# A change to a kernel

A Trainium2 kernel in Tile. Each change is traced through the code before it is run; then its result is given, and at the end why.

## The inputs

From the reference program:

~~~python
D_MODEL = 1024
BATCH = 1
SEQ = 1024
DEPTH = 1
DEC_BATCH = 8
DEC_SEQ = 4
PAST_LEN = 1024
PAGE_SIZE = 128
CHUNK = 128
A_GROUPS = 4
A_GROUP_DIM = 128
A_WIDTH = A_GROUPS * A_GROUP_DIM
HEAD_DIM = 64
KV_HEADS = 4
DIL_PAIRS = ((128, 1), (512, 4), (2048, 16))
N_DIL = len(DIL_PAIRS)
Q_HEADS = N_DIL * KV_HEADS
Q_W = Q_HEADS * HEAD_DIM
KV_W = KV_HEADS * HEAD_DIM
BAND = 128
MAX_WINDOW = 2048
C_WIDTH = 512
CONV_W = 3
D_FF = -(-(8 * D_MODEL) // (3 * 256)) * 256
EPS = 1e-6
SPLIT_SIZES = (A_WIDTH, A_WIDTH, Q_W, KV_W, KV_W, C_WIDTH, C_WIDTH, C_WIDTH, D_MODEL, D_MODEL, D_MODEL)
SPLIT_IDX = tuple(sum(SPLIT_SIZES[:i + 1]) for i in range(len(SPLIT_SIZES) - 1))
IN_W = sum(SPLIT_SIZES)
kernel_name = 'hybrid_gated_gmlp_dilated_conv_decoder_step'
_drawn_inputs = setup_inputs
def setup_inputs(seed: int = 0) -> dict:
    key = jax.random.key(seed)
    ks = jax.random.split(key, 24)
    f32 = jnp.float32
    def nrm(i, shape, scale):
        return jax.random.normal(ks[i], shape, f32) * scale
    win = min(MAX_WINDOW, PAST_LEN)
    return {
        'x_prompt': nrm(0, (BATCH, SEQ, D_MODEL), 1.0),
        'x_sample': nrm(1, (DEC_BATCH, DEC_SEQ, D_MODEL), 1.0),
        'cache_k_win': nrm(2, (DEPTH, DEC_BATCH, win, KV_HEADS, HEAD_DIM), 1.0),
        'cache_v_win': nrm(3, (DEPTH, DEC_BATCH, win, KV_HEADS, HEAD_DIM), 1.0),
        'state_conv': nrm(4, (DEPTH, DEC_BATCH, CONV_W - 1, C_WIDTH), 1.0),
        'g_pre_mix': 1.0 + nrm(5, (DEPTH, D_MODEL), 0.02),
        'g_post_mix': 1.0 + nrm(6, (DEPTH, D_MODEL), 0.02),
        'g_pre_ffn': 1.0 + nrm(7, (DEPTH, D_MODEL), 0.02),
        'g_post_ffn': 1.0 + nrm(8, (DEPTH, D_MODEL), 0.02),
        'w_in': nrm(9, (DEPTH, D_MODEL, IN_W), D_MODEL ** -0.5),
        'a_ln_g': 1.0 + nrm(10, (DEPTH, A_WIDTH), 0.02),
        'a_ln_b': nrm(11, (DEPTH, A_WIDTH), 0.02),
        'a_ws': nrm(12, (DEPTH, A_GROUPS, CHUNK, CHUNK), CHUNK ** -0.5),
        'a_bs': 1.0 + nrm(13, (DEPTH, A_GROUPS, CHUNK), 0.02),
        'c_conv_w': nrm(14, (DEPTH, CONV_W, C_WIDTH), CONV_W ** -0.5),
        'c_conv_b': nrm(15, (DEPTH, C_WIDTH), 0.02),
        'w_br_a': nrm(16, (DEPTH, A_WIDTH, D_MODEL), A_WIDTH ** -0.5),
        'w_br_b': nrm(17, (DEPTH, KV_W, D_MODEL), KV_W ** -0.5),
        'w_br_c': nrm(18, (DEPTH, C_WIDTH, D_MODEL), C_WIDTH ** -0.5),
        'b_gate': nrm(19, (DEPTH, 3 * D_MODEL), 0.02),
        'w_o': nrm(20, (DEPTH, D_MODEL, D_MODEL), D_MODEL ** -0.5),
        'w_ff_gate': nrm(21, (DEPTH, D_MODEL, D_FF), D_MODEL ** -0.5),
        'w_ff_up': nrm(22, (DEPTH, D_MODEL, D_FF), D_MODEL ** -0.5),
        'w_ff_down': nrm(23, (DEPTH, D_FF, D_MODEL), D_FF ** -0.5),
    }
def setup_inputs(seed=0):
    import zlib
    import numpy as np
    out = dict(_drawn_inputs(seed))
    spreads = {}
    factors = {'g_post_mix': 3.324,
     'g_pre_ffn': 3.443,
     'g_post_ffn': 56.138,
     'a_ln_g': 19.941,
     'a_ln_b': 20.26,
     'a_bs': 6.192,
     'c_conv_b': 4.378,
     'b_gate': 8.0}
    for name, (base, spread) in spreads.items():
        noise = np.random.default_rng([zlib.crc32(name.encode()), seed]).standard_normal(out[name].shape)
        drawn = base * np.exp(spread * noise) if base else spread * noise
        out[name] = jnp.asarray(drawn.astype(out[name].dtype))
    for name, factor in factors.items():
        out[name] = (out[name] * factor).astype(out[name].dtype)
    return out
~~~

## The kernel

This version passes the check below. Parts that the changes do not touch are left out, as marked.

~~~python
from contextlib import ExitStack, nullcontext
from itertools import chain
import concourse.bass as bass
import concourse.tile as tile
from concourse import mybir
from concourse._compat import with_exitstack
F32 = mybir.dt.float32
F32R = mybir.dt.float32r
AF = mybir.ActivationFunctionType
ALU = mybir.AluOpType
AX = mybir.AxisListType
P = 128
D = 1024
KD = D // P
TP = 1024
TS = 32
T = TP + TS
NB = 3
BW = T // NB
# ... lines 20 to 25 stand in the diff
FF = 2816
NF = FF // P
DIL = (1, 4, 16)
EPS = 1e-6
NEG = -1.0e30
REFETCH = 4
NKS = 672
SLOPES = [[2.0 ** (-8.0 * (g * NKV + h + 1) / 12.0) * DIL[g] for h in range(NKV)] for g in range(3)]
U_K, U_UA, U_Q, U_C, U_G = 0, 2, 6, 12, 24
U_BA, U_BC, U_BB = 48, 52, 56
U_O, U_FF = 58, 66
N_UNITS = U_FF + 3 * NF
def _unit_order():
    n = [(u, False) for u in range(U_G)]
    n[U_UA + 1] = (U_UA + 1, True)
    for br, u0 in enumerate((U_BA, U_BC)):
        for j in range(KD):
            n.append((U_G + br * 8 + j, False))
            if j % 2 == 0:
# ... lines 45 to 66 stand in the diff
        serial[0] += 1
# ... lines 68 to 73 stand in the diff
        if tag is None:
# ... lines 75 to 80 stand in the diff
            fill(t, src)
        return t
# ... lines 83 to 99 stand in the diff
        raw = wp.tile([P, 1024], F32, tag="wr", name=nm("wr"), bufs=3)
        pace[0] = nc.sync.dma_start(out=raw, in_=i["w"][n])
        return raw
    def fill(out, in_):
        with tc.issue_after(pace[0].ins):
            nc.sync.dma_start(out=out, in_=in_)
# ... lines 106 to 112 stand in the diff
        split(raw, hi, lo, nc.gpsimd if U_O <= n < U_O + KD and not spare else None)
        return hi, lo
    def ahead(n):
        while len(ready) < n and fetched[0] < len(order):
            m, spare = order[fetched[0]]
            ready.append((m, fetch(m, spare)))
            fetched[0] += 1
    def unit(n, more=1):
        ahead(1 + more)
        m, halves = ready.pop(0)
        assert m == n, (m, n)
        return halves
    def bs(b):
        return slice(b * BW, (b + 1) * BW)
    ones = const("ones", [P, P])
    nc.vector.memset(ones, 1.0)
# ... lines 129 to 138 stand in the diff
        t = tmp("tb")[:, :w]
# ... lines 140 to 152 stand in the diff
            out = small([P, LW], "rstd", 1)[:, :w]
        nc.vector.transpose(out, t)
        return out
    vecs = const("vecs", [P, 72])
    nc.sync.dma_start(out=vecs, in_=i["vecs"])
    G_PM, G_QM, G_PF, G_QF, V_BG, V_CW, V_CB = 0, 8, 16, 24, 32, 56, 68
    def vec(off):
        return vecs[:, off : off + 1]
    h_hi = [U(F32R) for _ in range(KD)]
    h_lo = [U(F32R) for _ in range(KD)]
    def load_blk(src, parts=1, ts=None):
        ts = ts or [U() for _ in range(3)]
        for q in range(3):
            n = min(3, KD - 3 * q)
            step = n if parts == 1 else 1
            for c in range(0, n, step):
                nc.sync.dma_start(
                    out=ts[q][:, c * BW : (c + step) * BW], in_=src[:, 3 * q + c : 3 * q + c + step, :]
                )
        return ts
    def blk(ts, k):
        return ts[k // 3][:, (k % 3) * BW : (k % 3 + 1) * BW]
    def first_sums(xt):
        sums = []
        for q in range(2):
            ssum = small([P, LW], "ssum", 3)[:, :BW]
            for k in range(4 * q, 4 * q + 4):
                sq = ssum if k % 4 == 0 else tmp()[:, :BW]
                nc.scalar.activation(sq, blk(xt, k), AF.Square)
                if k % 4:
                    nc.vector.tensor_add(ssum, ssum, sq)
            sums.append(ssum)
        return sums
    def proj(w, b, ps):
        for k in range(KD):
            c = slice(k * P, (k + 1) * P)
            mm3(
                ps[:, :BW],
                (w[0][:, c], w[1][:, c]),
                (h_hi[k][:, bs(b)], h_lo[k][:, bs(b)]),
                k == 0,
                k == KD - 1,
# ... lines 195 to 203 stand in the diff
            return f(*args)
    def scale_in(b, xt, k0, k1):
        for k in range(k0, k1):
            x, hi, lo = blk(xt, k), h_hi[k][:, bs(b)], h_lo[k][:, bs(b)]
            with tc.issue_after(after[0]):
                last = nc.scalar.activation(hi, x, AF.Copy, scale=vec(G_PM + k))
            after[0] = last.ins
            nc.vector.scalar_tensor_tensor(
                out=lo, in0=x, scalar=vec(G_PM + k), in1=hi.bitcast(F32), op0=ALU.mult, op1=ALU.subtract
            )
    def rows_norm(b, xt):
        rstd(*then(first_sums, xt), out=rb[:, bs(b)], soon=False)
    xts = [[U() for _ in range(3)] for _ in range(NB)]
    claim(*xts[1], *xts[2])
    raw = [wp.tile([P, 1024], F32, tag="wr", name=nm("wr"), bufs=3)]
    for k in range(KD):
        if k % 4 == 0:
            cs = slice(k * P, (k + 4) * P)
            nc.sync.dma_start(out=raw[0][:, cs], in_=i["w"][U_K][:, cs])
        nc.sync.dma_start(out=blk(xts[0], k), in_=i["xT"][0][:, k, :])
    raw += [load(U_K + 1), load(U_UA)]
    w4 = [[wp.tile([P, 1024], F32R, tag=t, name=nm(t), bufs=3) for t in ("wh", "wl")]]
    for k in range(0, KD, 4):
        cs = slice(k * P, (k + 4) * P)
        then(split, raw[0][:, cs], w4[0][0][:, cs], w4[0][1][:, cs])
        scale_in(0, xts[0], k, k + 4)
    for q, (m, spare) in enumerate(order[1:4]):
        w4.append(then(fetch, m, spare, raw[q + 1] if q < 2 else None))
    fetched[0] = 4
    for b in (1, 2):
        load_blk(i["xT"][b], KD, xts[b])
    for b in range(NB):
# ... lines 236 to 243 left out
        for f in range(4):
            dst = (kT[f] if f < 2 else uT[f - 2])[:, bs(b)]
# ... lines 246 to 251 left out
    def wv_half(c):
        wv = []
        for k2 in range(KD // 2):
            raw = wp.tile([P, 1024], F32, tag="wr", name=nm("wr"), bufs=3)
            nc.sync.dma_start(out=raw[:, : 2 * HV], in_=i["wv"][c, k2])
            hi, lo = U(F32R), U(F32R)
# ... lines 258 to 261 left out
    hs = wp.tile([P, 1024], F32R, tag="wh", name=nm("wh"), bufs=3)
# ... lines 263 to 284 left out
    ps = psum("t")
# ... lines 286 to 384 left out
        for half in range(2):
# ... lines 386 to 395 left out
        ps = psum("s")
# ... lines 397 to 408 left out
    def regroup(dst, ps, g, b):
        d, n0, n = DIL[g], b * BW, PB[b]
# ... lines 411 to 439 left out
    for g in range(3):
# ... lines 441 to 468 left out
        for hp in range(2):
# ... lines 470 to 473 left out
            bias = U()[:, :512].rearrange("p (h k) -> p h k", h=2)
            fill(bias, i["bias"][f].rearrange("p (h k) -> p h k", h=2))
            ot = U(F32, TP)
            claim(ot)
            oT[g][hp] = ot
            po, late = [None], []
            def values(n, nk, pT):
                if n % 4 == 0:
                    po[0] = psum("o")
                for c in range(nk):
                    kb = n - nk + 1 + c
                    for h in range(2):
                        hd = (hp * 2 + h) * 64
                        at = (h * nk + c) * P
                        nc.tensor.matmul(
# ... lines 489 to 492 left out
                            stop=c == nk - 1,
                        )
                if n % 4 == 3:
                    nc.scalar.copy(ot[:, (n // 4) * 512 : (n // 4 + 1) * 512], po[0])
            for n in range(8):
                two = n > 0 if g == 0 else (n % 2 == 1 if g == 1 else False)
                nk = 2 if two else 1
                c0 = 0 if (two or g == 2) else P
# ... lines 501 to 507 stand in the diff
                    ps = pss[h][:, (n % 2) * 256 : (n % 2) * 256 + nk * P]
                    nc.tensor.matmul(
                        ps,
                        qT[hs_, n * P : (n + 1) * P],
                        kg[hp][hs_, k0 : k0 + nk * P],
# ... lines 513 to 515 left out
                    nc.vector.tensor_tensor_reduce(
                        out=pt[:, h, : nk * P],
                        in0=ps,
                        in1=bias[:, h, c0 : c0 + nk * P],
                        scale=1.0,
                        scalar=-3.0e38,
                        op0=ALU.add,
# ... lines 523 to 525 left out
                nc.vector.tensor_scalar(
                    out=nmax, in0=stg[:, n, hp * 2 : hp * 2 + 2], scalar1=-1.0, scalar2=None, op0=ALU.mult
                )
                for h in range(2):
                    sc = pt[:, h, : nk * P]
                    nc.scalar.activation(
# ... lines 532 to 534 left out
                        bias=nmax[:, h : h + 1],
                        accum_out=stg[:, n, 4 + hp * 2 + h : 5 + hp * 2 + h],
                    )
                tp = psum("t")
                for h in range(2):
                    for c in range(nk):
                        at = (h * nk + c) * P
                        last = nc.tensor.transpose(tp[:, at : at + P], pt[:, h, c * P : (c + 1) * P], ident)
                pT = tmp("tb")
                nc.vector.tensor_copy(pT[:, : 2 * nk * P], tp[:, : 2 * nk * P])
                late.append((n, nk, pT))
                if n % 2 and n > 1:
                    with tc.issue_after(last.ins):
                        for _ in range(2):
# ... lines 549 to 557 left out
                nc.scalar.dma_start(out=sd[k], in_=sv[:, :, k, :])
        else:
            sd = st_dram[:, 2, :].rearrange("(p i r) e -> r p i e", i=8, r=2)
            for r in range(2):
# ... lines 562 to 568 stand in the diff
        hp, bg = se // 2, se % 2
        msk = U()
        fill(msk[:, :NKS], i["maskS"][se])
        kv = [U() for _ in range(5)]
# ... lines 573 to 576 left out
        for _ in range(3):
            yield
        pa, pb = psum("s"), psum("s")
        for j in range(4):
            b = bg * 4 + j
            qb = qs[:, hp, b, :]
            r = slice(32 * j, 32 * j + 32)
# ... lines 584 to 587 left out
        m0 = small([P, 1], "m0")
        m = stS[:, 0, se : se + 1]
        nc.vector.tensor_tensor_reduce(
            out=s[:, :512], in0=pa, in1=msk[:, :512], scale=1.0, scalar=-3.0e38,
            op0=ALU.add, op1=ALU.max, accum_out=m0,
        )
        nc.vector.tensor_tensor_reduce(
            out=s[:, 512:NKS], in0=pb[:, :160], in1=msk[:, 512:NKS], scale=1.0, scalar=m0,
            op0=ALU.add, op1=ALU.max, accum_out=m,
        )
        nm_ = small([P, 1], "nms")
        nc.vector.tensor_scalar(out=nm_, in0=m, scalar1=-1.0, scalar2=None, op0=ALU.mult)
        nc.scalar.activation(
            s[:, :NKS], s[:, :NKS], AF.Exp, bias=nm_, accum_out=stS[:, 1, se : se + 1]
        )
        yield
        pT = U()
        tp = psum("t")
# ... lines 606 to 608 left out
        tp = psum("t")
# ... lines 610 to 613 left out
        yield
        po = psum("o")
        for j in range(4):
            r = slice(32 * j, 32 * j + 32)
# ... lines 618 to 623 left out
                )
            nc.tensor.matmul(
                po[r, :P], pT[:TS, 640 + 32 * j : 640 + 32 * j + 32], v_smp[:, hp * P : (hp + 1) * P],
                start=False, stop=True,
# ... lines 628 to 637 stand in the diff
            xs.append((hi, lo))
        return xs
    def mix_groups():
        sel_raw = U()[:12, : 6 * P]
# ... lines 642 to 646 left out
        yield
        mg = [stn[:, :, g, 0:4] for g in range(3)]
# ... lines 649 to 652 left out
        nc.vector.tensor_tensor(out=mx, in0=mg[0], in1=mg[1], op=ALU.max)
        nc.vector.tensor_tensor(out=mx, in0=mx, in1=mg[2], op=ALU.max)
        for g in range(3):
            nc.vector.tensor_tensor(out=rw[:, :, g * 4 : g * 4 + 4], in0=mg[g], in1=mx, op=ALU.subtract)
        nc.scalar.activation(rw, rw, AF.Exp)
        for g in range(3):
            dst = den if g == 0 else dtmp
            nc.vector.tensor_tensor(out=dst, in0=rw[:, :, g * 4 : g * 4 + 4], in1=dn[g], op=ALU.mult)
            if g:
                nc.vector.tensor_add(den, den, dtmp)
        nc.vector.reciprocal(den, den)
        for g in range(3):
            s = rw[:, :, g * 4 : g * 4 + 4]
            nc.vector.tensor_tensor(out=s, in0=s, in1=den, op=ALU.mult)
        yield
        yield
        rT = U(F32R, TP)[:12], U(F32R, TP)[:12]
        for half in range(2):
            tp = psum("t")
            for n in range(4):
                nc.tensor.transpose(tp[:12, n * P : (n + 1) * P], rw[:, half * 4 + n, :], ident)
            cols = slice(half * 512, (half + 1) * 512)
            split(tp[:12], rT[0][:, cols], rT[1][:, cols])
        yield
        ob = [U(), U()]
        for hp in range(2):
            for g in range(3):
                for half in range(2):
                    ps = psum("s")
                    for q in range(2):
                        nc.tensor.matmul(
                            ps,
                            sel12[:, (g * 2 + hp) * P : (g * 2 + hp + 1) * P],
                            rT[q][:, half * 512 : (half + 1) * 512],
# ... lines 687 to 690 left out
                    n0 = half * 512 // d
                    src = oT[g][hp].rearrange("p (c a) -> p a c", c=d)[:, n0 : n0 + 512 // d, :]
                    psv = ps.rearrange("p (a c) -> p a c", c=d)
                    dst = ob[hp][:, half * 512 : (half + 1) * 512]
# ... lines 695 to 701 stand in the diff
                        nc.vector.tensor_add(dst, dst, t5)
                yield
            nc.scalar.dma_start(out=outs[4 + hp][:, :TP], in_=ob[hp][:, :TP])
    def sample_sum():
        tp = psum("t")
        nc.tensor.transpose(tp[:4, :P], stS[:, 0, :], ident)
        nc.tensor.transpose(tp[:4, P : 2 * P], stS[:, 1, :], ident)
        sT = tmp()[:4, : 2 * P]
# ... lines 710 to 712 left out
        yield
        mxs = small([4, 4, 8], "mxs", 1)
        nc.vector.tensor_tensor(out=mxs, in0=mv4[:, :, 0, :], in1=mv4[:, :, 1, :], op=ALU.max)
        nc.vector.tensor_tensor(out=mxs, in0=mxs, in1=mv4[:, :, 2, :], op=ALU.max)
        ws = tmp()[:4, :P]
        nc.vector.memset(ws, 0.0)
        wv4 = ws.rearrange("p (j g x) -> p j g x", j=4, x=8)
        for g in range(3):
            nc.vector.tensor_tensor(out=wv4[:, :, g, :], in0=mv4[:, :, g, :], in1=mxs, op=ALU.subtract)
        nc.scalar.activation(ws, ws, AF.Exp)
        dsum = small([4, 4, 8], "dsum", 1)
        dt2 = small([4, 4, 8], "dt2", 1)
        for g in range(3):
            dst = dsum if g == 0 else dt2
            nc.vector.tensor_tensor(out=dst, in0=wv4[:, :, g, :], in1=dv4[:, :, g, :], op=ALU.mult)
            if g:
                nc.vector.tensor_add(dsum, dsum, dt2)
        nc.vector.reciprocal(dsum, dsum)
        for g in range(3):
            nc.vector.tensor_tensor(out=wv4[:, :, g, :], in0=wv4[:, :, g, :], in1=dsum, op=ALU.mult)
        yield
        tp = psum("t")
        nc.tensor.transpose(tp[:, :4], ws, ident[:4, :4])
        rS = small([P, 4], "rS", 1)
        nc.vector.tensor_copy(rS, tp[:, :4])
        for hp in range(2):
            yield
            ps = psum("t")
            for bg in range(2):
                se = hp * 2 + bg
                nc.vector.scalar_tensor_tensor(
                    out=oS[:, se, :], in0=oS[:, se, :], scalar=rS[:, se : se + 1], in1=hmask, op0=ALU.mult, op1=ALU.mult
                )
                nc.tensor.matmul(ps[:, bg * 16 : bg * 16 + 16], oS[:, se, :], selS, start=True, stop=True)
            obs = small([P, TS], "obs")
            nc.scalar.copy(obs, ps[:, :TS])
# ... lines 749 to 751 left out
    def conv(f, z, yb):
        nc.vector.tensor_mul(z, z, rb)
        zs = small([P, 8, 6], "zs")
        nc.vector.tensor_copy(zs[:, :, 0:2], cst[:, f])
        nc.vector.tensor_copy(zs[:, :, 2:6], z[:, TP:].rearrange("p (b t) -> p b t", t=4))
# ... lines 757 to 763 stand in the diff
            out=y[:, :TP], in0=z[:, :TP], scalar1=cw[2], scalar2=cb_, op0=ALU.mult, op1=ALU.add
        )
        ys = y[:, TP:].rearrange("p (b t) -> p b t", t=4)
        nc.vector.tensor_scalar(
            out=ys, in0=zs[:, :, 2:6], scalar1=cw[2], scalar2=cb_, op0=ALU.mult, op1=ALU.add
        )
        for s in (1, 2):
            nc.vector.scalar_tensor_tensor(
                out=y[:, s:TP], in0=z[:, : TP - s], scalar=cw[2 - s], in1=y[:, s:TP], op0=ALU.mult, op1=ALU.add
            )
            nc.vector.scalar_tensor_tensor(
                out=ys, in0=zs[:, :, 2 - s : 6 - s], scalar=cw[2 - s], in1=ys, op0=ALU.mult, op1=ALU.add
            )
            yield
# ... lines 778 to 781 left out
        yield
    attn = chain(mix_groups(), *(sample_set(se) for se in range(4)), sample_sum())
    taps = iter(())
    def tick():
        next(taps, None)
        next(attn, None)
    for f in range(4):
        z, yb = U(), U()
        for q, dst in enumerate((z, yb)):
            w = unit(U_C + 3 * f + q)
            for b in range(NB):
                ps = psum("mm")
                proj(w, b, ps)
# ... lines 795 to 801 stand in the diff
            proj(w, b, ps)
# ... lines 803 to 809 stand in the diff
        s = sig[:, bs(b)]
# ... lines 811 to 833 stand in the diff
        xs = branch_in(o0, 4) if br else xs_a
        for j in range(KD):
# ... lines 836 to 1013 stand in the diff
            a, x = acc[f][:, ts], x1[f][:, ts]
            nc.vector.scalar_tensor_tensor(
                out=a, in0=a, scalar=vec(G_QF + f), in1=r, op0=ALU.mult, op1=ALU.mult
            )
            (nc.vector if b == NB - 1 and f % 3 else nc.gpsimd).tensor_add(x, x, a)
            nc.sync.dma_start(out=o["yT"][:, f, ts], in_=x)
    sums = []
    for b, ts in enumerate(LB):
        w = ts.stop - ts.start
        before, sums = sums, [small([P, LW], "ssum", 3)[:, :w]]
        for f in range(KD):
            ps = ff_down(prev, ws, f, ts)
            a = acc[f][:, ts]
            last = nc.vector.tensor_tensor(out=a, in0=ps, in1=a, op=ALU.add)
            sq = tmp()[:, :w] if f else sums[0]
            nc.scalar.activation(sq, a, AF.Square)
            if f > 5 and b == NB - 1:
                sums.append(sq)
# ... lines 1032 to 1043 stand in the diff
    "v": (T, 256),
    "conv": (P, 4, 18),
    "av": (TS, AW),
}
def _shape_constants(np):
# ... lines 1049 to 1052 left out
    bias = np.full((6, P, 2, 2 * P), NEG)
    for g in range(3):
        for hp in range(2):
            for h in range(2):
                sl = SLOPES[g][hp * 2 + h]
                if g < 2:
                    bias[g * 2 + hp, :, h] = np.where((dist >= 0) & (dist <= P), -sl * dist, NEG)
                else:
                    bias[g * 2 + hp, :, h, :P] = np.where((q // 64 == k2 // 64) & (q >= k2), sl * (k2 - q), NEG)
# ... lines 1062 to 1103 left out
def _lay_out(np, a):
# ... lines 1105 to 1122 left out
    for f in range(NF):
        units += [cols(a["w_ff_gate"][0], f * P), cols(a["w_ff_up"][0], f * P)]
        units.append(a["w_ff_down"][0][f * P : (f + 1) * P])
    def fvec(v):
        return v.reshape(-1, P).T
    vecs = [fvec(a[n][0]) for n in ("g_pre_mix", "g_post_mix", "g_pre_ffn", "g_post_ffn")]
    bg = fvec(a["b_gate"][0])
    vecs.append(bg)
    vecs.append(a["c_conv_w"][0].reshape(3, 4, P).transpose(2, 1, 0).reshape(P, 12))
    vecs.append(fvec(a["c_conv_b"][0]))
    ws = a["a_ws"][0].transpose(2, 0, 1)
    ws_s = np.zeros((8, 4, 4, 8, 4), ws.dtype)
    for b in range(8):
        ws_s[b, :, :, b, :] = ws[:4, :, :4]
    pos = cache_positions()
    kc = a["cache_k_win"][0][:, pos].reshape(2, 4, 5, P, 2, P).transpose(4, 0, 5, 1, 2, 3)
    vc = a["cache_v_win"][0][:, pos].reshape(2, 4, 5, P, 2, P).transpose(4, 0, 3, 1, 2, 5)
    kv = [kc[:, :, :, :, :4], kc[:, :, :, :, 4], vc]
# ... lines 1141 to 1146 stand in the diff
        "vecs": np.concatenate(vecs, 1),
        "ln": np.stack([a["a_ln_g"][0], a["a_ln_b"][0], a["a_bs"][0].reshape(AW)]),
        "wsT": ws.reshape(P, AW),
        "wsS": ws_s.reshape(TS, 4 * TS),
        "cst": a["state_conv"][0].reshape(8, 2, 4, P).transpose(3, 2, 0, 1),
        "kv": kv.reshape(2, 2, P, 5, 1024).transpose(0, 1, 3, 2, 4),
    }
def kernel(**inputs):
# ... lines 1155 to 1170 left out
    y = r["out_yT"].transpose(2, 1, 0).reshape(T, D)
    k = r["out_kT"].T
    v = r["out_v"]
    conv = r["out_conv"].transpose(2, 1, 0).reshape(18, 512)
# ... lines 1175 to 1186 left out
~~~

## The check

Each version is built for the chip and then run in the instruction-level simulator with its race detector on. The run must end, and the outputs must be finite and agree with the reference within bounds. A version can fail by a data race, a semaphore race, a deadlock, NaN or inf, wrong values, a read of memory that it has not written, or a refusal by the build. The simulator fills memory that was never written with NaN and refuses most reads of bytes that still belong to an earlier tile. Tile gives a tile its slot at its first write; tiles of one tag take their slots in the order in which the code first writes them, while other ready work may be reordered; a deadlock over slots is found when the kernel is built.

## Change 1, to the kernel above

~~~diff
--- before.py
+++ after.py
@@ -20,6 +20,8 @@
 PB = (BW, BW, TP - 2 * BW)
 LB = (slice(0, 384), slice(384, 768), slice(768, T))
 LW = 384
+QW = T // 4
+QP = 288
 H = 64
 NKV = 4
 AW = 512
@@ -45,22 +47,19 @@
                 n.append((u0 + j // 2, False))
     n += [(u, False) for u in (U_G + 16, U_BB, *range(U_G + 17, U_G + 21), U_BB + 1, *range(U_G + 21, U_G + 24))]
     n += [(U_O + f, f >= REFETCH) for f in range(KD)]
-    n += [(U_O + f, False) for f in range(REFETCH)] * (NB - 1)
-    for f in range(0, NF, 2):
-        n += [(U_FF + 3 * (f + q // 2) + q % 2, f == 0 and q == 3) for q in range(4)]
-        if 0 < f < NF - 2:
-            n += [(U_FF + 3 * (f - 2 + q) + 2, False) for q in range(2)]
-    n += [(U_FF + 3 * f + 2, True) for f in range(NF - 4, NF)]
+    n += [(U_O + f, False) for f in range(REFETCH)] * 3
     return n
 @with_exitstack
 def tile_decoder_step(ctx: ExitStack, tc: tile.TileContext, i, o):
     nc = tc.nc
     SB, PS = bass.MemoryType.SB, bass.MemoryType.PSUM
     cp = ctx.enter_context(tc.tile_pool(name="cp", bufs=1))
-    up = ctx.enter_context(tc.tile_pool(name="up", bufs=35))
+    up = ctx.enter_context(tc.tile_pool(name="up", bufs=32))
     wp = ctx.enter_context(tc.tile_pool(name="wp", bufs=3))
     sp = ctx.enter_context(tc.tile_pool(name="sp", bufs=2))
-    pp = ctx.enter_context(tc.tile_pool(name="pp", bufs=2, space=PS))
+    front = ExitStack()
+    vp = front.enter_context(tc.tile_pool(name="vp", bufs=3))
+    pp = front.enter_context(tc.tile_pool(name="pp", bufs=2, space=PS))
     dp = ctx.enter_context(tc.tile_pool(name="dp", bufs=1, space=bass.MemoryType.DRAM))
     serial = [0]
     def nm(s):
@@ -68,6 +67,8 @@
         return f"{s}_{serial[0]}"
     def U(dt=F32, w=T):
         return up.tile([P, w], dt, tag="U", name=nm("U"))
+    def V(dt=F32):
+        return vp.tile([P, T], dt, tag="V", name=nm("V"))
     banks = {"mm": 2, "s": 4, "t": 1, "o": 1}
     turn = [0]
     def psum(tag=None):
@@ -75,6 +76,8 @@
             turn[0] += 1
             tag = ("mm", "s", "s")[turn[0] % 3]
         return pp.tile([P, 512], F32, tag=tag, name=nm(tag), bufs=banks[tag])
+    def norm_bank():
+        return psum("t")
     def const(name, shape, src=None, dt=F32):
         t = cp.tile(shape, dt, tag=name, name=name)
         if src is not None:
@@ -83,17 +86,17 @@
     def small(shape, tag, bufs=2, dt=F32):
         return sp.tile(shape, dt, tag=tag, name=nm(tag), bufs=bufs)
     def tmp(tag="ta"):
-        return small([P, 512], tag, 3)
+        return small([P, 2 * QW], tag, 3)
     def claim(*tiles):
         for t in tiles:
             nc.gpsimd.memset(t[:, :1].bitcast(F32), 0.0)
     def split(x, hi, lo, eng=None):
         nc.scalar.copy(hi, x)
         (eng or nc.vector).tensor_tensor(out=lo, in0=x, in1=hi.bitcast(F32), op=ALU.subtract)
-    def mm3(out, w, x, start, stop):
-        nc.tensor.matmul(out, w[0], x[0], start=start, stop=False)
-        nc.tensor.matmul(out, w[0], x[1], start=False, stop=False)
-        nc.tensor.matmul(out, w[1], x[0], start=False, stop=stop)
+    def mm3(out, w, x, start, stop, onto=False):
+        nc.tensor.matmul(out, w[0], x[0], start=start, stop=False, skip_group_check=onto)
+        nc.tensor.matmul(out, w[0], x[1], start=False, stop=False, skip_group_check=onto)
+        nc.tensor.matmul(out, w[1], x[0], start=False, stop=stop, skip_group_check=onto)
     order = _unit_order()
     ready, fetched, pace = [], [0], [None]
     def load(n):
@@ -106,7 +109,8 @@
     def fetch(n, spare=False, raw=None):
         raw = raw or load(n)
         if spare:
-            hi, lo = U(F32R)[:, :1024], U(F32R)[:, :1024]
+            kept = U_O <= n < U_O + REFETCH + 2
+            hi, lo = (V(F32R) if kept else U(F32R))[:, :1024], (V(F32R) if n == U_O + REFETCH else U(F32R))[:, :1024]
         else:
             hi = wp.tile([P, 1024], F32R, tag="wh", name=nm("wh"), bufs=3)
             lo = wp.tile([P, 1024], F32R, tag="wl", name=nm("wl"), bufs=3)
@@ -129,10 +133,10 @@
     eps_t = const("eps_t", [P, 1])
     nc.vector.memset(eps_t, EPS)
     last = nc.scalar.activation(small([P, 12], "r4")[:, :4], ones[:, :4], AF.Square)
-    def rstd(*sums, out=None, soon=True, eps=None):
+    def rstd(*sums, out=None, soon=True):
         w = sums[0].shape[-1]
         n = w // 32
-        ps = psum("t")
+        ps = norm_bank()
         with tc.high_priority() if soon else nullcontext():
             for q, s in enumerate(sums):
                 nc.tensor.matmul(ps[:, :w], ones, s, start=q == 0, stop=q == len(sums) - 1)
@@ -140,13 +144,7 @@
         nc.vector.transpose(t, ps[:, :w])
         r = small([P, 12], "r4")[:, :n]
         tv = t.rearrange("p (c q) -> p c q", q=32)
-        if eps is None:
-            nc.scalar.activation(r, tv[:, :, 0], AF.Sqrt, bias=eps_t, scale=1.0 / D)
-        else:
-            nc.vector.scalar_tensor_tensor(
-                out=r, in0=tv[:, :, 0], scalar=1.0 / D, in1=eps, op0=ALU.mult, op1=ALU.add
-            )
-            nc.scalar.activation(r, r, AF.Sqrt)
+        nc.scalar.activation(r, tv[:, :, 0], AF.Sqrt, bias=eps_t, scale=1.0 / D)
         nc.vector.reciprocal(r, r)
         nc.vector.tensor_copy(tv, r.unsqueeze(2).to_broadcast([P, n, 32]))
         if out is None:
@@ -195,9 +193,9 @@
             )
     def scaled(out, ps, b):
         nc.vector.tensor_tensor(out=out, in0=ps[:, :BW], in1=rb[:, bs(b)], op=ALU.mult)
-    kT = [U(), U()]
+    kT = [V(), V()]
     uT = [U(), U()]
-    rb = U()
+    rb = V()
     after = [last.ins]
     def then(f, *args):
         with tc.issue_after(after[0]):
@@ -501,7 +499,7 @@
                 k0 = (n - nk + 1) * P
                 if n % 2 == 0:
                     pss = [psum("s"), psum("s")]
-                pt = tmp().rearrange("p (h k) -> p h k", h=2)
+                pt = tmp()[:, :512].rearrange("p (h k) -> p h k", h=2)
                 nmax = small([P, 2], "nmax", 4)
                 for h in range(2):
                     hs_ = slice(h * 64, (h + 1) * 64)
@@ -562,7 +560,7 @@
                 nc.scalar.dma_start(out=sd[r], in_=stg[r * 64 : (r + 1) * 64])
     selS = const("selS", [P, 16], i["selS"])
     stS = const("stS", [P, 2, 4])
-    oSt = U()
+    oSt = V()
     hmask = oSt[:, 512:640]
     oS = oSt[:, :512].rearrange("p (s e) -> p s e", s=4)
     def sample_set(se):
@@ -628,10 +626,10 @@
             )
         nc.scalar.copy(oS[:, se, :], po[:, :P])
         yield
-    def branch_in(o0, nk):
+    def branch_in(o0, nk, raw=V):
         xs = []
         for k in range(nk):
-            t = U()
+            t = raw()
             fill(t, outs[o0 + k])
             hi, lo = U(F32R), U(F32R)
             split(t, hi, lo)
@@ -695,7 +693,7 @@
                     if g == 0:
                         nc.vector.tensor_tensor(out=dst, in0=ps, in1=oT[0][hp][:, half * 512 : (half + 1) * 512], op=ALU.mult)
                     else:
-                        t5 = tmp("tb")
+                        t5 = tmp("tb")[:, :512]
                         nc.vector.tensor_tensor(
                             out=t5.rearrange("p (a c) -> p a c", c=d), in0=psv, in1=src, op=ALU.mult
                         )
@@ -757,7 +755,7 @@
         nc.vector.tensor_copy(convo[:, f, 0:2], z[:, TP - 2 : TP])
         nc.vector.tensor_copy(convo[:, f, 2:18].rearrange("p (b t) -> p b t", t=2), zs[:, :, 4:6])
         yield
-        y = U()
+        y = V()
         cw = [vec(V_CW + 3 * f + t) for t in range(3)]
         cb_ = vec(V_CB + f)
         nc.vector.tensor_scalar(
@@ -795,7 +793,7 @@
                 scaled(dst[:, bs(b)], ps, b)
                 tick()
         if f == 3:
-            xs_a = branch_in(0, 4)
+            xs_a = branch_in(0, 4, U)
         w = unit(U_C + 3 * f + 2)
         for b in range(NB):
             ps = psum("mm")
@@ -803,7 +801,7 @@
             nc.vector.tensor_tensor(out=z[:, bs(b)], in0=ps[:, :BW], in1=z[:, bs(b)], op=ALU.mult)
             tick()
         taps = conv(f, z, yb)
-    mg_t = [[] for _ in range(NB)]
+    mg = []
     def gate_block(w, sig, v, b):
         ps = psum()
         proj(w, b, ps)
@@ -811,23 +809,22 @@
         scaled(s, ps, b)
         nc.scalar.activation(s, s, AF.Sigmoid, bias=vec(V_BG + v))
     def gate(u, v):
-        sig, w = U(), unit(u)
+        sig, w = V(), unit(u)
         for b in range(NB):
             gate_block(w, sig, v, b)
             tick()
         return sig
-    def merge(j, b, sig, w, xs, first=False):
-        ps = psum()
+    def merge(j, ts, sig, w, xs, first=False):
+        ps = psum()[:, : ts.stop - ts.start]
         nk = len(xs)
         for k in range(nk):
             c = ((j % (KD // nk)) * nk + k) * P
             mm3(
-                ps[:, :BW], (w[0][:, c : c + P], w[1][:, c : c + P]), (xs[k][0][:, bs(b)], xs[k][1][:, bs(b)]),
+                ps, (w[0][:, c : c + P], w[1][:, c : c + P]), (xs[k][0][:, ts], xs[k][1][:, ts]),
                 k == 0, k == nk - 1,
             )
-        dst = blk(mg_t[b], j)
-        s = sig[:, bs(b)]
-        nc.vector.tensor_tensor(out=dst if first else s, in0=ps[:, :BW], in1=s, op=ALU.mult)
+        dst, s = mg[j][:, ts], sig[:, ts]
+        nc.vector.tensor_tensor(out=dst if first else s, in0=ps, in1=s, op=ALU.mult)
         if not first:
             nc.vector.tensor_add(dst, dst, s)
     for br, (o0, u0, v0) in enumerate(((0, U_BA, 0), (6, U_BC, 16))):
@@ -836,178 +833,263 @@
             sig = gate(U_G + br * 8 + j, v0 + j)
             if j % 2 == 0:
                 wbr = unit(u0 + j // 2)
+            if br == 0:
+                mg.append(U())
             for b in range(NB):
-                if br == 0 and j % 3 == 0:
-                    mg_t[b].append(U())
-                merge(j, b, sig, wbr, xs, br == 0)
+                merge(j, bs(b), sig, wbr, xs, br == 0)
     xs = branch_in(4, 2)
-    for j in range(KD - 1):
+    for j in range(KD):
         sig = gate(U_G + 16 + j, 8 + j)
         if j % 4 == 0:
             wbr = unit(U_BB + j // 4)
-        for b in range(NB):
-            merge(j, b, sig, wbr, xs)
-    sig, w = U(), unit(U_G + 23)
+        if j < KD - 1:
+            for b in range(NB):
+                merge(j, bs(b), sig, wbr, xs)
+    def qs_(q):
+        return slice(q * QW, (q + 1) * QW)
+    def qblk(ts, k):
+        return ts[k // 4][:, (k % 4) * QW : (k % 4 + 1) * QW]
     mx_hi, mx_lo = [], []
-    for b in range(NB):
-        gate_block(w, sig, 15, b)
-        merge(KD - 1, b, sig, wbr, xs)
-        mx_hi.append([])
-        mx_lo.append([])
+    for q in range(4):
+        merge(KD - 1, qs_(q), sig, wbr, xs)
+        mx_hi.append([U(F32R), U(F32R)])
+        mx_lo.append([U(F32R), U(F32R)])
         for j in range(KD):
-            if j % 3 == 0:
-                mx_hi[b].append(U(F32R))
-                mx_lo[b].append(U(F32R))
-            split(blk(mg_t[b], j), blk(mx_hi[b], j), blk(mx_lo[b], j))
+            split(mg[j][:, qs_(q)], qblk(mx_hi[q], j), qblk(mx_lo[q], j))
     x1_dram = dp.tile([P, KD, T], F32, tag="x1_dram", name="x1_dram")
-    h2 = []
-    mixes = [None] * NB
-    held, sums2 = [], [None] * NB
-    def wo_mm(b, f0, f1):
+    mixes, held = [None] * 4, []
+    def wo_mm(q, f0, f1):
         if f0 == 0:
-            mixes[b] = [U(), U(), U()], small([P, LW], "ssum", 3)[:, :BW]
-            if b == 0:
-                claim(*mixes[b][0])
-        mix, ssum = mixes[b]
+            mixes[q] = [U(), U()], [U(), U()], small([P, LW], "ssum", 3)[:, :QP]
+            first = qblk(mixes[q - 1][0] if q else mx_hi[0], 0)[:, :1].bitcast(F32)
+            for t in (*mixes[q][0], *mixes[q][1]):
+                nc.gpsimd.tensor_copy(t[:, :1], first)
+            for c in range(2):
+                nc.sync.dma_start(out=mixes[q][1][c], in_=i["xQ"][q, c])
+        mix, _, ssum = mixes[q]
         for f in range(f0, f1):
-            if b == 0 or f < REFETCH:
+            if q == 0 or f < REFETCH:
                 w = unit(U_O + f)
                 if f >= REFETCH:
                     held.append(w)
             else:
                 w = held[f - REFETCH]
-            ps = psum()
+            ps = psum()[:, :QW]
             for k in range(KD):
                 c = slice(k * P, (k + 1) * P)
-                mm3(ps[:, :BW], (w[0][:, c], w[1][:, c]), (blk(mx_hi[b], k), blk(mx_lo[b], k)), k == 0, k == KD - 1)
-            nc.scalar.copy(blk(mix, f), ps[:, :BW])
-            sq = ssum if f == 0 else tmp()[:, :BW]
-            nc.scalar.activation(sq, ps[:, :BW], AF.Square)
-            if f:
-                nc.vector.tensor_add(ssum, ssum, sq)
-    def norm_in(b):
-        xts[b] = load_blk(i["xT"][b])
-        h2.append(([U(F32R) for _ in range(3)], [U(F32R) for _ in range(3)]))
-        claim(*h2[b][0], *h2[b][1])
-    rf = U()
-    def wo_norm(b):
-        mix, ssum = mixes[b]
-        r = rstd(ssum)
-        sums2[b] = small([P, LW], "ssum", 3)[:, :BW]
+                mm3(ps, (w[0][:, c], w[1][:, c]), (qblk(mx_hi[q], k), qblk(mx_lo[q], k)), k == 0, k == KD - 1)
+            nc.scalar.copy(qblk(mix, f), ps)
+            sq = ssum[:, :QW] if f == 0 else tmp()[:, :QW]
+            nc.scalar.activation(sq, ps, AF.Square)
+            if f == 0:
+                nc.scalar.activation(ssum[:, QW:], ps[:, : QP - QW], AF.Square)
+            else:
+                nc.vector.tensor_add(ssum[:, :QW], ssum[:, :QW], sq)
+    def wo_norm(q):
+        mix, x, ssum = mixes[q]
+        r = rstd(ssum)[:, :QW]
+        s2 = small([P, LW], "ssum", 3)[:, :QP]
         for f in range(KD):
-            t, hi, lo = blk(mix, f), blk(h2[b][0], f), blk(h2[b][1], f)
+            t = qblk(mix, f)
             nc.vector.scalar_tensor_tensor(
                 out=t, in0=t, scalar=vec(G_QM + f), in1=r, op0=ALU.mult, op1=ALU.mult
             )
-            nc.vector.tensor_add(t, t, blk(xts[b], f))
-            nc.scalar.activation(hi, t, AF.Copy, scale=vec(G_PF + f))
-            nc.vector.scalar_tensor_tensor(
-                out=lo, in0=t, scalar=vec(G_PF + f), in1=hi.bitcast(F32), op0=ALU.mult, op1=ALU.subtract
-            )
-            sq = tmp("tb")[:, :BW] if f else sums2[b]
+            nc.vector.tensor_add(t, t, qblk(x, f))
+            sq = tmp("tb")[:, :QW] if f else s2[:, :QW]
             nc.scalar.activation(sq, t, AF.Square)
-            if f:
-                nc.vector.tensor_add(sums2[b], sums2[b], sq)
+            if f == 0:
+                nc.scalar.activation(s2[:, QW:], t[:, : QP - QW], AF.Square)
+            else:
+                nc.vector.tensor_add(s2[:, :QW], s2[:, :QW], sq)
             if f % 2:
                 yield
-        for q in range(3):
-            n = min(3, KD - 3 * q)
+        for c in range(2):
             nc.scalar.dma_start(
-                out=x1_dram[:, 3 * q : 3 * q + n, bs(b)],
-                in_=mix[q][:, : n * BW].rearrange("p (f t) -> p f t", f=n),
+                out=x1_dram[:, 4 * c : 4 * c + 4, qs_(q)], in_=mix[c].rearrange("p (f t) -> p f t", f=4)
             )
-    def ff_norm(b):
-        rstd(sums2[b], out=rf[:, bs(b)], soon=False)
-    for b in range(NB):
-        if b:
-            norm_in(b - 1)
-            wo_mm(b, 0, 1)
-            part = wo_norm(b - 1)
-            for f in range(1, 6):
-                next(part, None)
-                wo_mm(b, f, f + 1)
-            wo_mm(b, 6, KD)
-            ff_norm(b - 1)
-        else:
-            wo_mm(b, 0, KD)
-    norm_in(2)
-    acc = [None] * KD
-    def ff_in(w, b):
-        ps = psum()
-        for k in range(KD):
-            c = slice(k * P, (k + 1) * P)
-            mm3(ps[:, :BW], (w[0][:, c], w[1][:, c]), (blk(h2[b][0], k), blk(h2[b][1], k)), k == 0, k == KD - 1)
-        return ps
-    def ff_gate(w, b):
-        ps = ff_in(w, b)
-        s = tmp()[:, :BW]
-        nc.vector.tensor_tensor(out=s, in0=ps[:, :BW], in1=rf[:, bs(b)], op=ALU.mult)
-        nc.scalar.activation(s, s, AF.Silu)
-        return s
-    def ff_mul(w, b, s, a):
-        ps = ff_in(w, b)
-        nc.vector.tensor_tensor(out=s, in0=ps[:, :BW], in1=s, op=ALU.mult)
-        split(s, a[0][:, bs(b)], a[1][:, bs(b)])
-    def ff_up(f):
-        wg, wu = unit(U_FF + 3 * f), unit(U_FF + 3 * f + 1)
-        a = U(F32R), U(F32R)
-        for b in range(NB):
-            ff_mul(wu, b, ff_gate(wg, b), a)
-        return a
-    def ff_up_first():
-        a = [(U(F32R), U(F32R)) for _ in range(2)]
-        w = [unit(U_FF), unit(U_FF + 1), unit(U_FF + 3), unit(U_FF + 4, 0)]
-        part = wo_norm(2)
-        for q in range(2):
-            for b in range(2):
-                ff_mul(w[2 * q + 1], b, ff_gate(w[2 * q], b), a[q])
-                next(part, None)
-        next(part, None)
-        ff_norm(2)
-        for q in range(2):
-            ff_mul(w[2 * q + 1], 2, ff_gate(w[2 * q], 2), a[q])
-        return a
+        r = rstd(s2)[:, :QW]
+        for f in range(KD):
+            nc.vector.scalar_tensor_tensor(
+                out=qblk(x, f), in0=qblk(mix, f), scalar=vec(G_PF + f), in1=r, op0=ALU.mult, op1=ALU.mult
+            )
+            if f % 2:
+                yield
+    sets = [[None] * 7, [None] * 7]
+    def halves(s):
+        (b11, b21), (b12, b22) = mixes[2 * s][1], mixes[2 * s + 1][1]
+        def put(n, x):
+            hi, lo = U(F32R), U(F32R)
+            split(x, hi, lo)
+            sets[s][n] = hi, lo
+        def sub(out, a, b):
+            nc.vector.tensor_tensor(out=out, in0=a, in1=b, op=ALU.subtract)
+        put(0, b11)
+        yield
+        put(1, b21)
+        yield
+        put(6, b22)
+        t3 = U()
+        sub(t3, b22, b12)
+        yield
+        put(3, t3)
+        sub(b12, b12, b11)
+        put(4, b12)
+        yield
+        sub(b22, b22, b12)
+        put(2, b22)
+        yield
+        sub(b21, b21, b22)
+        put(5, b21)
+        yield
+    def part(*gens):
+        for g in gens:
+            if next(g, 1) is None:
+                return
+    todo = []
+    for q in range(4):
+        for f in range(KD):
+            wo_mm(q, f, f + 1)
+            part(*todo)
+        todo.append(wo_norm(q))
+        if q % 2:
+            todo.append(halves(q // 2))
+    front.close()
+    wx = ctx.enter_context(tc.tile_pool(name="wx", bufs=1, reuse_waits="tile"))
+    pf = ctx.enter_context(tc.tile_pool(name="pf", bufs=4, space=PS, reuse_waits="tile"))
+    turns = {"wr": 0, "wh": 0, "wl": 0}
+    def ring(tag, dt=F32R):
+        turns[tag] += 1
+        if turns[tag] % 4 == 0:
+            return wx.tile([P, 1024], dt, tag=tag + "x", name=nm(tag), bufs=1)
+        return wp.tile([P, 1024], dt, tag=tag, name=nm(tag), bufs=3)
+    def pair():
+        return pf.tile([P, 1024], F32, tag="pair", name=nm("pair"), bufs=4)
+    def raw_unit(n):
+        t = ring("wr", F32)
+        nc.sync.dma_start(out=t, in_=i["w"][n])
+        return t
+    def halved(n0, n1):
+        r0, r1 = raw_unit(n0), raw_unit(n1)
+        a, b = slice(0, 512), slice(512, 1024)
+        def both(x):
+            hi, lo = ring("wh"), ring("wl")
+            split(x, hi, lo)
+            return (hi[:, a], lo[:, a]), (hi[:, b], lo[:, b])
+        def put(out, x, y, op):
+            nc.vector.tensor_tensor(out=out, in0=x, in1=y, op=op)
+        a11, a12 = both(r0)
+        s1 = tmp()[:, :512]
+        put(s1, r1[:, a], r1[:, b], ALU.add)
+        put(r1[:, a], r0[:, a], r1[:, a], ALU.subtract)
+        put(r0[:, a], s1, r0[:, a], ALU.subtract)
+        put(r0[:, b], r0[:, b], r0[:, a], ALU.subtract)
+        s2, s4 = both(r0)
+        h1 = U(F32R)
+        split(s1, h1[:, a], h1[:, b])
+        s3, a22 = both(r1)
+        return a11, a12, s2, s3, (h1[:, a], h1[:, b]), a22, s4
+    def product(ps, w, n, ss, start=True):
+        for e, s in enumerate(ss):
+            out = ps[:, e * 512 : e * 512 + QW]
+            for k in range(4):
+                c = slice(k * P, (k + 1) * P)
+                x = [t[:, k * QW : (k + 1) * QW] for t in sets[s][n]]
+                mm3(out, (w[n][0][:, c], w[n][1][:, c]), x, start and k == 0, k == 3, onto=not start)
+    def view(ps, ss):
+        return ps.rearrange("p (s t) -> p s t", s=2)[:, : len(ss), :QW]
+    def norm_bank():
+        return pair()
+    a_dram = dp.tile([NF, P, T], F32, tag="a_dram", name="a_dram")
+    def gate_up(f, w, ss, a):
+        n = len(ss)
+        av = a.rearrange("p (s h t) -> p s h t", s=2, h=2)[:, ss[0] : ss[0] + n]
+        def e(tag):
+            return tmp(tag).rearrange("p (s t) -> p s t", s=2)[:, :n]
+        def add(out, ps, y):
+            nc.vector.tensor_tensor(out=out, in0=view(ps, ss), in1=y, op=ALU.add)
+        p1, u2, u3, t22 = e("ta"), e("tb"), e("ta"), e("tb")
+        A, B = pair(), pair()
+        product(A, w, 0, ss)
+        nc.scalar.copy(p1, view(A, ss))
+        product(B, w, 2, ss)
+        add(u2, B, p1)
+        product(A, w, 1, ss, start=False)
+        nc.scalar.activation(av[:, :, 0], view(A, ss), AF.Silu)
+        C, E = pair(), pair()
+        product(C, w, 3, ss)
+        add(u3, C, u2)
+        product(E, w, 4, ss)
+        add(t22, E, u3)
+        product(C, w, 5, ss, start=False)
+        t21 = e("ta")
+        add(t21, C, u2)
+        nc.vector.tensor_tensor(out=av[:, :, 0], in0=t21, in1=av[:, :, 0], op=ALU.mult)
+        product(E, w, 6, ss, start=False)
+        add(av[:, :, 1], E, u2)
+        nc.scalar.activation(av[:, :, 1], av[:, :, 1], AF.Silu)
+        nc.vector.tensor_tensor(out=av[:, :, 1], in0=t22, in1=av[:, :, 1], op=ALU.mult)
+    def spill(f, a):
+        nc.scalar.dma_start(out=a_dram[f], in_=a)
+    for g in todo[:-2]:
+        for _ in g:
+            pass
+    w = halved(U_FF, U_FF + 1)
+    a = U()
+    gate_up(0, w, (0,), a)
+    for g in todo[-2:]:
+        for _ in g:
+            pass
+    gate_up(0, w, (1,), a)
+    spill(0, a)
+    for f in range(1, NF):
+        w = halved(U_FF + 3 * f, U_FF + 3 * f + 1)
+        a = U()
+        gate_up(f, w, (0, 1), a)
+        spill(f, a)
+    acc = [U() for _ in range(KD)]
+    turn[0] = 0
+    half = [None]
+    def bank():
+        turn[0] += 1
+        if turn[0] % 2:
+            half[0] = pair()
+            return half[0][:, :512]
+        return half[0][:, 512:]
+    def a_in(f):
+        t = U()
+        nc.sync.dma_start(out=t, in_=a_dram[f])
+        hi, lo = U(F32R), U(F32R)
+        split(t, hi, lo)
+        return hi, lo
+    def down_unit(f):
+        r = raw_unit(U_FF + 3 * f + 2)
+        hi, lo = ring("wh"), ring("wl")
+        split(r, hi, lo)
+        return hi, lo
     def ff_down(aa, ws, f, ts):
-        ps = psum()
         c = slice(f * P, (f + 1) * P)
         n = len(aa)
-        out = ps[:, : ts.stop - ts.start]
+        out = bank()[:, : ts.stop - ts.start]
         for k in range(n):
             mm3(out, (ws[k][0][:, c], ws[k][1][:, c]), (aa[k][0][:, ts], aa[k][1][:, ts]), k == 0, k == n - 1)
         return out
-    prev = ff_up_first()
-    for f0 in range(2, NF, 2):
-        cur = [ff_up(f0), ff_up(f0 + 1)]
-        if f0 == NF - 2:
-            prev += cur
-            break
-        ws = [unit(U_FF + 3 * (f0 - 2 + q) + 2) for q in range(2)]
+    nxt = [(a_in(f), down_unit(f)) for f in range(2)]
+    for f0 in range(0, NF - 4, 2):
+        cur = nxt
+        nxt = [(a_in(f), down_unit(f)) for f in range(f0 + 2, f0 + 4)]
         for f in range(KD):
-            if f0 == 2:
-                acc[f] = U()
             for b in range(NB):
-                ps = ff_down(prev, ws, f, bs(b))
+                ps = ff_down([x for x, _ in cur], [y for _, y in cur], f, bs(b))
                 a = acc[f][:, bs(b)]
-                if f0 == 2:
+                if f0 == 0:
                     nc.scalar.copy(a, ps)
                 else:
                     nc.vector.tensor_tensor(out=a, in0=ps, in1=a, op=ALU.add)
-        prev = cur
-    ws = [unit(U_FF + 3 * f + 2) for f in range(NF - 4, NF)]
+    nxt += [(a_in(f), down_unit(f)) for f in range(NF - 2, NF)]
+    prev, ws = [x for x, _ in nxt], [y for _, y in nxt]
     x1 = [U() for _ in range(KD)]
     for f in range(KD):
         nc.sync.dma_start(out=x1[f], in_=x1_dram[:, f, :])
-    epsf = []
-    for ts in LB:
-        w = ts.stop - ts.start
-        t = tmp("tb")[:, :w]
-        nc.vector.transpose(t, rf[:, ts])
-        e = small([P, 12], "epsf", 3)[:, : w // 32]
-        tv = t.rearrange("p (c q) -> p c q", q=32)[:, :, 0]
-        nc.vector.tensor_tensor(out=e, in0=tv, in1=tv, op=ALU.mult)
-        nc.vector.reciprocal(e, e)
-        nc.vector.tensor_scalar(out=e, in0=e, scalar1=EPS, scalar2=None, op0=ALU.mult)
-        epsf.append(e)
     def finish(b, r, f0, f1):
         ts = LB[b]
         for f in range(f0, f1):
@@ -1032,12 +1114,12 @@
             elif f:
                 nc.vector.tensor_add(sums[0], sums[0], sq)
             if f == 1 and b:
-                r = rstd(*before, soon=False, eps=epsf[b - 1])
+                r = rstd(*before, soon=False)
         if b:
             finish(b - 1, r, 0, 6)
             with tc.issue_after(last.ins):
                 finish(b - 1, r, 6, KD)
-    finish(NB - 1, rstd(*sums, soon=False, eps=epsf[NB - 1]), 0, KD)
+    finish(NB - 1, rstd(*sums, soon=False), 0, KD)
 _OUTS = {
     "yT": (P, KD, T),
     "kT": (256, T),
@@ -1141,6 +1223,7 @@
     kv = np.concatenate([t.reshape(2, 2, P, -1) for t in kv], 3)
     return {
         "xT": x.reshape(NB, BW, KD, P).transpose(0, 3, 2, 1),
+        "xQ": x.reshape(4, QW, 2, 4, P).transpose(0, 2, 4, 3, 1).reshape(4, 2, P, T),
         "w": np.stack(units),
         "wv": np.concatenate([w_in[:, 512:1024], w_in[:, 2048:2304]], 1)
         .reshape(KD // 2, 2, P, 2, 384).transpose(3, 0, 2, 1, 4).reshape(2, KD // 2, P, 768),
~~~

### Trace

1. The diff, hunk by hunk.
- Constants `QW` = 264 and `QP` = 288.
- `_unit_order` ends after three REFETCH rounds; FF units leave the list.
- `up` goes 35 to 32; new `vp` (3 slots), and `pp` moves into `front`.
- `V`, `norm_bank`, and `tmp` 512 to 528 columns.
- `mm3` gains `onto`; spare fetches put three halves in V.
- `rstd` loses `eps`.
- `kT`, `rb`, `oSt`, `y`, `sig` and the raw tiles of `branch_in` go to V, except `xs_a`.
- `mg` is eight full-width tiles; the last merge, output projection and norm run by quarters.
- `halves`, `halved`, `product`, `gate_up`: seven products per 2x2 block. The result goes through `a_dram`.
- `wx` and `pf` open after `front.close()`; the down projection is rewritten; input `xQ` is added.

2. V slots. `kT[0]`, `kT[1]`, `rb` fill three. `oSt` takes one of those that the key regrouping frees. Each conv's `y` rotates in the remaining slot. Could y(3) and sig0 block each other? The printed generators yield 10 (mix_groups), 4x6 (sample_set) and 4 (sample_sum): 38. Convolution gives 36 ticks, so all sample sets are traced before the first gate, and only `sample_sum` is left. At gate 0 V holds `rb`, `oSt`, sig0. y(3) needs a slot from either `oSt` or sig0. `sample_sum` takes no U or V tile, and sig0 needs only mg[0]; neither waits for y(3). No cycle.

3. U at that point: 16 `h_hi`/`h_lo`, 8 `xs_a` halves, z and yb = 26, then mg[0]. Set 3 traced its `pT` at tick 33, before `xs_a`, so its seven tiles release without a later tile. With branch 0 fully grown: 16 + 8 + 8 = 32, exactly the pool. Branch 1's halves need `xs_a` slots, released by merge 7, whose tiles were all written earlier. Its raw V tiles precede the next sig in order, and also wait only backward.

4. Last merge. `for j in range(KD)` leaves sig for j = 7, and `merge(KD - 1, qs_(q), ...)` covers 0:264 to 792:1056. mg 8 + xs 4 + 16 mx tiles = 28, with h freed by the last gate. `qblk` holds four blocks of 264 = 1056 columns, so each mx tile is full.

5. Weights. q = 0 takes U_O+0..7; q = 1..3 take 0..3, which matches `[(U_O + f, False) ...] * 3`. Spare units: 4 takes V,V; 5 takes V,U; 6 and 7 take U. That is 3 V and 5 U. `rb` and the last sig are free by then. U at q = 0: 16 + 4 + 5 = 25.

6. Claims. `nc.gpsimd.tensor_copy(t[:, :1], first)` reads SBUF only, and column 0 of mx_hi[0] or of mixes[q-1] is already written. The `xQ` DMA then overwrites the x tiles. Layout: transpose(0,2,4,3,1) of (4,264,2,4,P) gives (q, c, p, k, t), the order `qblk` reads.

7. Norm width. 264 is not a multiple of 32, so is the transpose fed unwritten columns? `nc.scalar.activation(ssum[:, QW:], ps[:, : QP - QW], AF.Square)` fills 264:288 with finite values, and s2 gets the same from t. n = 9 fits the 12-column r4. `ssum` tag, three slots: in q = 3 the live ones are ssum2, ssum3, s2_2; fits.

8. Generators. `part` advances the first unfinished one. Norm0 has 8 yields and fills q = 1; norm1 fills q = 2; halves0 uses 6 parts of q = 3, norm2 uses 2. U during halves0: mx 4, x tiles 4, mixes2 4, mixes3 4, weights 5 = 21; the puts go 23, 25, 27, t3 28, 30, then 30, 31, 32 as t3, b11, b12, b22 free. The peak is 32, and the weights and mx release independently anyway.

9. `front.close()`. Norm2's second `rstd` and all of norm3 run later. `norm_bank` is one cell in the enclosing function, rebound to `pair()` before the drain, and no held `pp` tile crosses a yield. wx needs 3 x 4096 = 12288 bytes where vp had 3 x 4224 = 12672. pf is 4 x 4 KiB = all 16 KiB of PSUM, as pp was. The waits on old tiles rest on `reuse_waits="tile"`.

10. Algebra. A rows are gate, up; B columns are two quarters. `r1[:, a]` = A11-A21 = S3; `r0[:, a]` = S1-A11 = S2; `r0[:, b]` = A12-S2 = S4. Both raw halves are split before the rewrites. B side: T3 = b22-b12 before b12 changes; T1 = b12-b11; T2 = b22-T1; entry 5 = b21-T2; entry 6 is b22 split beforehand.
C11 = P1+A12·b21. u2 = P1+S2T2, u3 = u2+S3T3, t22 = u3+S1T1 = C22. C gains A22(b21-T2), so t21 = C21. E gains S4·b22, and E+u2 = C12. All four are right.

11. Is accumulation after a read sound? A's second product starts with start=False. The Trainium skill's PSUM page says a matmul without first_mm adds where bits are set, and engine reads leave bits alone. Each e has its own bank (`e * 512`), and no other start lands in that tile's banks between. Tile orders the engine read against the later matmul in that bank. With ss = (1,) only bank 0 is written and `view` reads only it. Each Vector add has one PSUM input, so the second-input-reads-zero warning does not apply.

12. Slots in `gate_up`. ta: s1, p1, u3, t21; tb: u2, t22; three each suffice. U: 28 set halves + h1 + a = 30. While halves1 runs: 14 + h1 + a + 4 x tiles = 20, then peaks at 31. wh: three per `halved`, ring of four; the next waits only on earlier products. Pairs A, B, C, E fill four, and each releases by its own reads.

13. `a` order is (s, h, t), so s·528 + h·264 is token order; both s halves are written before `spill(0, a)`. The DRAM tile carries the read dependency to `a_in`.

14. Down projection. f0 = 0..16 handles units 0..17, then nxt holds 18,19 plus 20,21. wh ring: two current and two next = 4; at the end four. `bank()` alternates banks of one pair, each first matmul starting its own. `acc` is copied at f0 = 0 before any add. U at the end: acc 8 + halves 8 + x1 8 = 24.

15. Final norm. h2 now already carries its rstd, so the plain `EPS` is the reference form; the old `epsf` compensation goes with `rf`. Widths 384, 384, 288 divide by 32.

16. Space. `tmp` adds 6 x 64 = 384 bytes, `epsf` leaves; 32 + 3 tiles equal the former 35. Constants are partly left out, so the total cannot be formed; growth is small. Of the full-width `tmp` users shown, `pt` and `t5` are cut to 512.

17. Weighing. No fault followed through. The riskiest access is `product(A, w, 1, ss, start=False)` onto a closed group; it is closed by the private banks and `product(A, w, 0, ss)` setting the bits, together with `skip_group_check=onto` in `mm3`. Remaining doubt lies in pool reuse after `front.close()` and the unseen space total. The forecast is a pass.

Verdict before the run: it passes the check (chance of passing: 80 in 100).

### Result

The version passed the check.

## Why change 1 passed

A near version deadlocked:

~~~text
DeadlockException: Deadlock detected!
Tile U_810_5685 (needed by I-5687, InstTensorTensor from kernel.py::95) is waiting for a slot of tag 'U' of pool 'up' (bufs=32); all of that tag's slots are held by U_10_91, U_11_92, U_12_93, U_13_94, U_14_95, U_15_96, U_16_97, U_17_98, U_2_83, U_3_84, U_4_85, U_5_86, U_6_87, U_709_4683, U_720_4817, U_734_4954, U_745_5085, U_759_5222, U_770_5353, U_784_5490, U_795_5621, U_7_88, U_800_5666, U_801_5667, U_803_5672, U_804_5673, U_806_5678, U_807_5679, U_808_5682, U_809_5684, U_8_89, U_9_90.
[cut]
~~~

From that version to this one (the hunks that bear on the fault; 4 others are left out):

~~~diff
--- before.py
+++ after.py
@@ -627,8 +627,8 @@
         nc.scalar.copy(oS[:, se, :], po[:, :P])
         yield
-    def branch_in(o0, nk):
+    def branch_in(o0, nk, raw=V):
         xs = []
         for k in range(nk):
-            t = U()
+            t = raw()
             fill(t, outs[o0 + k])
             hi, lo = U(F32R), U(F32R)
@@ -794,5 +794,5 @@
                 tick()
         if f == 3:
-            xs_a = branch_in(0, 4)
+            xs_a = branch_in(0, 4, U)
         w = unit(U_C + 3 * f + 2)
         for b in range(NB):
~~~

The tight place is the entry to branch 1, where `xs = branch_in(o0, 4)` runs while `h_hi`/`h_lo` (16 U tiles) serve later gates and `mg` (8) holds the running merge. With `up` at 32 slots, that leaves 8, exactly the four hi/lo pairs. `def branch_in(o0, nk, raw=V)` with `t = raw()` keeps each staging tile out of that tag.

The near version used `t = U()`. Its message lists U_2 to U_17 (16), eight tiles from U_709 to U_795 (`mg`), and three finished pairs: U_800/801, U_803/804, U_806/807. U_808 is the fourth raw tile and U_809 its hi half, which makes 32. U_810 is the lo half. The subtract in `split` must write it, and the same subtract is the last reader of U_808 and needs U_809, so neither can be released first: 33 tiles for 32 slots.

The message prints the slot rule; mapping ids to tiles follows from the code's order of `U()` calls. `xs_a = branch_in(0, 4, U)` may keep raw tiles in U because it runs before any `mg` tile is made. The four other hunks between the two versions are not printed; they are given as not bearing on the fault. Tile found the near version's cycle at build, so nothing reached a chip.

The trace in hindsight. The forecast was right. Step 3 decided it: "16 + 8 + 8 = 32, exactly the pool", with branch 1's raw tiles in V. It did not say that one raw tile in U would make 33, and step 17 named `product(A, w, 1, ss, start=False)` as riskiest instead. Step 2's yield count rests on printed yields only, with lines of those generators left out, and step 16 leaves the space total open. The pass settles for the checker the doubts about pool reuse after `front.close()`, the space total and the second accumulation onto a read bank; for a chip it settles neither the pool reuse nor the second accumulation.

To carry over. When a change shrinks a shared tag and makes long-lived tiles in it, count at each staging helper the persistent tiles plus every output plus the one raw tile that the last output's write still reads.
